# A change to a kernel

A Trainium2 kernel in Tile. Each change is traced through the code before it is run; then its result is given, and at the end why.

## The inputs

From the reference program:

~~~python
D_MODEL = 1024
BATCH = 1
SEQ = 1024
DEPTH = 2
N_MIXERS = 2
HG_HEADS = 8
HG_DK = D_MODEL // HG_HEADS
HG_DV = D_MODEL // HG_HEADS
HG_KDIM = HG_HEADS * HG_DK
HG_VDIM = HG_HEADS * HG_DV
HG_CHUNK = 64
N_HGRN = (DEPTH + 1) // 2
LRU_WIDTH = D_MODEL
LRU_BLOCKS = 4
LRU_BW = LRU_WIDTH // LRU_BLOCKS
CONV_WIDTH = 4
LRU_C = 8.0
N_LRU = DEPTH // 2
D_FF = ((8 * D_MODEL // 3 + 255) // 256) * 256
EPS = 1e-6
kernel_name = "hgrn2_rglru_interleaved_trunk"
_drawn_inputs = setup_inputs
def setup_inputs(seed: int = 0) -> dict:
    key = jax.random.key(seed)
    ks = jax.random.split(key, 24)
    f32 = jnp.float32
    D = D_MODEL
    def nrm(k, shape, fan_in):
        return jax.random.normal(k, shape, f32) * (fan_in ** -0.5)
    x = jax.random.normal(ks[0], (BATCH, SEQ, D), f32)
    norm_mix = 1.0 + 0.02 * jax.random.normal(ks[1], (DEPTH, D), f32)
    norm_ffn = 1.0 + 0.02 * jax.random.normal(ks[2], (DEPTH, D), f32)
    norm_final = 1.0 + 0.02 * jax.random.normal(ks[3], (D,), f32)
    hgrn_w_in = nrm(ks[4], (N_HGRN, D, 2 * HG_KDIM + 2 * HG_VDIM), D)
    hgrn_lb = 0.1 * jax.random.normal(ks[5], (N_HGRN + 1, HG_KDIM), f32)
    hgrn_norm = 1.0 + 0.02 * jax.random.normal(ks[6], (N_HGRN, HG_DV), f32)
    hgrn_w_out = nrm(ks[7], (N_HGRN, HG_VDIM, D), HG_VDIM)
    lru_w_in = nrm(ks[8], (N_LRU, D, 2 * LRU_WIDTH), D)
    lru_conv_w = nrm(ks[9], (N_LRU, CONV_WIDTH, LRU_WIDTH), CONV_WIDTH)
    lru_conv_b = 0.01 * jax.random.normal(ks[10], (N_LRU, LRU_WIDTH), f32)
    lru_wa = nrm(ks[11], (N_LRU, LRU_BLOCKS, LRU_BW, LRU_BW), LRU_BW)
    lru_ba = 0.01 * jax.random.normal(ks[12], (N_LRU, LRU_WIDTH), f32)
    lru_wx = nrm(ks[13], (N_LRU, LRU_BLOCKS, LRU_BW, LRU_BW), LRU_BW)
    lru_bx = 0.01 * jax.random.normal(ks[14], (N_LRU, LRU_WIDTH), f32)
    a0 = jax.random.uniform(ks[15], (N_LRU, LRU_WIDTH), f32, 0.9, 0.999)
    s = a0 ** (1.0 / LRU_C)
    lru_lambda = jnp.log(s) - jnp.log1p(-s)
    lru_w_out = nrm(ks[16], (N_LRU, LRU_WIDTH, D), LRU_WIDTH)
    ffn_w_in = nrm(ks[17], (DEPTH, D, 2 * D_FF), D)
    ffn_w_out = nrm(ks[18], (DEPTH, D_FF, D), D_FF)
    return {"x": x, "norm_mix": norm_mix, "norm_ffn": norm_ffn, "norm_final": norm_final,
            "hgrn_w_in": hgrn_w_in, "hgrn_lb": hgrn_lb, "hgrn_norm": hgrn_norm, "hgrn_w_out": hgrn_w_out,
            "lru_w_in": lru_w_in, "lru_conv_w": lru_conv_w, "lru_conv_b": lru_conv_b,
            "lru_wa": lru_wa, "lru_ba": lru_ba, "lru_wx": lru_wx, "lru_bx": lru_bx,
            "lru_lambda": lru_lambda, "lru_w_out": lru_w_out,
            "ffn_w_in": ffn_w_in, "ffn_w_out": ffn_w_out}
def setup_inputs(seed=0):
    import zlib
    import numpy as np
    out = dict(_drawn_inputs(seed))
    spreads = {}
    factors = {'norm_ffn': 2.933,
     'norm_final': 27.164,
     'hgrn_lb': 6.736,
     'hgrn_norm': 4.136,
     'lru_ba': 200.0,
     'lru_bx': 64.0,
     'lru_conv_b': 8.0,
     'lru_wa': 3.044}
    for name, (base, spread) in spreads.items():
        noise = np.random.default_rng([zlib.crc32(name.encode()), seed]).standard_normal(out[name].shape)
        drawn = base * np.exp(spread * noise) if base else spread * noise
        out[name] = __import__('jax').numpy.asarray(drawn.astype(out[name].dtype))
    for name, factor in factors.items():
        out[name] = (out[name] * factor).astype(out[name].dtype)
    return out
~~~

## The kernel

This version passes the check below. Parts that the changes do not touch are left out, as marked.

~~~python
import math
from contextlib import ExitStack
import concourse.bass as bass
import concourse.tile as tile
from concourse import mybir
from concourse.masks import make_identity
from concourse._compat import with_exitstack
F32 = mybir.dt.float32
F32R = mybir.dt.float32r
I32 = mybir.dt.int32
U8 = mybir.dt.uint8
AF = mybir.ActivationFunctionType
ALU = mybir.AluOpType
P = 128
H = 512
EPS = 1e-6
GELU_C = 0.7978845608028654
N_ST, N_OUT = 7000.0, 1500.0
BLO = "010"
DELAY = {
    "n10": (7000.0, 3000.0),
    "n11": (6400.0, 2500.0),
# ... lines 23 to 27 left out
TAILS = (1, 3)
GRP = 4
LASTO = ((0, 0), None, (1, 0), None, (0, 1), (1, 1))
G_PL = 5500.0
LATE = 1
LASTC = 2
N_F, N_G = 2000.0, 2000.0
XC = 8, 0
Q1, Q2, Q3, Q4 = 4000.0, 600.0, 9000.0, 4
W_AT = (4, 6)
AHEAD = 3
NBT = 1
BT = ("F", "slab")
WL = "01000"
G_LV, G_PK, G_PU, G_PO, LAG = 1300.0, 1000.0, 1500.0, 5500.0, 1000.0
# ... lines 43 to 66 left out
):
    nc = tc.nc
    _, S, D = x.shape
    KT = D // P
    NHALF = S // H
    CPH = H // P
    DFF = ffn_w_out.shape[1]
    NH = hgrn_w_in.shape[2] // (4 * P)
    NB = lru_wa.shape[1]
    cp = ctx.enter_context(tc.tile_pool(name="const", bufs=1))
    sp = ctx.enter_context(tc.tile_pool(name="work", bufs=2))
    ps = ctx.enter_context(tc.tile_pool(name="psum", bufs=8, space=bass.MemoryType.PSUM))
    dp = ctx.enter_context(tc.tile_pool(name="spill", bufs=1, space=bass.MemoryType.DRAM))
    keep = tc.keep_in_program_order
    fix = [True]
    def ordered(f):
        def g(*args, **kwargs):
            ins = f(*args, **kwargs)
            return keep(ins) if fix[0] else ins
        return g
# ... lines 87 to 93 left out
    BUFS = {"slab": 57, "x": 16, "raw": 6, "whi": 6, "wlo": 6, "F": 1}
    def t2k(tag, name, dtype=F32):
        return sp.tile([P, H], dtype, tag=tag, name=name, bufs=BUFS.get(tag, 2))
    def slab(name, dtype=F32):
        return t2k("slab", name, dtype)
    def psb(name):
        return ps.tile([P, H], F32, tag="p", name=name, bufs=8)
    def pe(ins):
        return keep(ins)
    ident = cp.tile([P, P], F32, name="ident")
    make_identity(nc, ident[:])
    ones = cp.tile([P, P], F32, name="ones")
    nc.vector.memset(ones[:], 1.0)
    identi = cp.tile([P, P], U8, name="identi")
    nc.vector.tensor_copy(identi[:], ident[:])
    masks = {}
    def make_mask(m):
# ... lines 111 to 125 left out
        mi = cp.tile([P, P], U8, name=f"mask{m}")
# ... lines 127 to 129 left out
    xd = {(d, half): dp.tile([P, H], F32, name=f"xd{d}_{half}") for half in range(NHALF) for d in range(KT)}
    def half_of(d, half):
        if (d, half) not in xT:
            xT[d, half] = t2k("x", f"xT{d}_{half}")
        return xT[d, half][:]
    def put_away(d, half):
        nc.sync.dma_start(xd[d, half][:], half_of(d, half))
        del xT[d, half]
    def bring_back(ds, half):
        for d in ds:
            keep(nc.sync.dma_start(half_of(d, half), xd[d, half][:]))
    xr, sq0 = {}, {}
    def load_x(half, d):
        xr[half, d] = slab(f"xr{half}_{d}")
        dma(
            xr[half, d][:].rearrange("p (c f) -> p c f", f=P),
            x[0, half * H : (half + 1) * H, d * P : (d + 1) * P].rearrange("(c p) f -> p c f", p=P),
        )
    def turn_x(half, d):
        pt = psb(f"ptx{half}_{d}")
        for i in range(CPH):
            pe(nc.tensor.transpose(pt[:, i * P : (i + 1) * P], xr[half, d][:, i * P : (i + 1) * P], ident[:]))
        return pt
    def square_x(half, d):
        sq = t2k("A" if d else "u", f"sqx{half}_{d}")
        act(sq[:], xr[half, d][:], AF.Square)
        if d:
            keep(nc.gpsimd.tensor_tensor(sq0[half][:], sq0[half][:], sq[:], ALU.add))
        else:
            sq0[half] = sq
    def factors_x(half):
        st = sp.tile([P, CPH], F32, tag="st0", name=f"st0_{half}")
        sq = sq0[half][:].rearrange("p (c f) -> p c f", f=P)
        keep(nc.vector.tensor_reduce(st[:], sq, mybir.AxisListType.X, ALU.add))
        rs = cp.tile([P, CPH], F32, name=f"rsx{half}")
        vcopy(rs[:], rsqrt(f"n0{half}", st[:], 1.0 / D, CPH))
        return rs[:]
    def split(name, src, tag="slab", lo_engine=None, kept=False):
        hi = t2k({"slab": "slab", "w": "whi"}[tag], f"hi_{name}", F32R)
        lo = t2k({"slab": "slab", "w": "wlo"}[tag], f"lo_{name}", F32R)
        act(hi[:], src, AF.Copy)
        ins = (lo_engine.tensor_tensor if lo_engine else tt)(lo[:], src, hi[:], ALU.subtract)
        if kept:
            keep(ins)
        return hi, lo
    def halves(name, src, lo_engine=None):
        hi, lo = slab(f"hi_{name}", F32R), slab(f"lo_{name}", F32R)
        act(hi[:], src, AF.Copy)
        sub = (lo_engine or nc.vector).tensor_tensor
        return (hi, lo), lambda: keep(sub(lo[:], src, hi[:], ALU.subtract))
    def load(name, src):
        raw = t2k("raw", f"raw_{name}")
        w = raw[:]
        if len(src.shape) == 3:
            w = w.rearrange("p (k f) -> p k f", k=src.shape[1])
        dma(w, src)
        return raw[:]
    def w_cols(name, w, c0, tag="w", lo_engine=None):
        src = w[:, c0 : c0 + P].rearrange("(k p) f -> p k f", p=P)
        raws = [load(f"{name}_{j}", src[:, 4 * j : 4 * j + 4, :]) for j in range(KT // 4)]
        res = []
        for j, raw in enumerate(raws):
            hi, lo = split(f"{name}_{j}", raw, tag, lo_engine)
            res += [(hi[:, k * P : (k + 1) * P], lo[:, k * P : (k + 1) * P]) for k in range(4)]
        return res
    def w_row(name, w, r, lo_engine=None, tag="w"):
        raws = [load(f"{name}_{j}", w[r : r + P, j * H : (j + 1) * H]) for j in range(D // H)]
        res = []
        for j, raw in enumerate(raws):
            hi, lo = split(f"{name}_{j}", raw, tag, lo_engine)
            res += [(hi[:, k * P : (k + 1) * P], lo[:, k * P : (k + 1) * P]) for k in range(4)]
        return res
    clock = [0.0]
    jobs, cores = [], []
    def step(c):
        try:
            c[1] = clock[0] + next(c[0])
        except StopIteration:
            (cores if c in cores else jobs).remove(c)
    def tick(ns):
        clock[0] += ns
        for c in jobs[:]:
            if c[1] <= clock[0]:
                step(c)
        for c in cores[:2]:
            if c[1] <= clock[0]:
                step(c)
    def start(gen):
        c = [gen, clock[0]]
        jobs.append(c)
        return c
    def finish(c):
        while c in jobs:
            step(c)
    def gemm(pt, ops, first=True, last=True, skip=False, ns=648):
        n = len(ops)
        for i, ((wh, wl), (xh, xl)) in enumerate(ops):
            st = (first and i == 0, last and i == n - 1)
            pe(mm(pt, wh, xh, start=st[0], stop=False, skip_group_check=skip))
            pe(mm(pt, wh, xl, start=False, stop=False, skip_group_check=skip))
            pe(mm(pt, wl, xh, start=False, stop=st[1], skip_group_check=skip))
            tick(ns)
    def rsqrt(name, src, scale, n):
        m = sp.tile([P, n], F32, tag="rs_m", name=f"rm_{name}")
        ts(m[:], src, scale, EPS, ALU.mult, ALU.add)
        yi = sp.tile([P, n], I32, tag="rs_i", name=f"ri_{name}")
        ts(yi[:], m[:].bitcast(I32), -0.5, 1597463007.0, ALU.mult, ALU.add)
        y = yi[:].bitcast(F32)
        for it in range(3):
            a = sp.tile([P, n], F32, tag="rs_a", name=f"ra_{name}_{it}")
            yn = sp.tile([P, n], F32, tag="rs_y", name=f"ry_{name}_{it}")
# ... lines 241 to 245 left out
    def norm_stats(name, half):
        acc = t2k("u", f"acc_{name}")
        act(acc[:], half_of(0, half), AF.Square)
        for d in range(1, KT):
            sq = t2k("A", f"sq_{name}_{d}")
            act(sq[:], half_of(d, half), AF.Square)
            tt(acc[:], acc[:], sq[:], ALU.add)
        yield DELAY[name][0]
        st = psb(f"st_{name}")
        for i in range(CPH):
            pe(mm(st[:, i : i + 1], acc[:, i * P : (i + 1) * P], ones[:, 0:1], start=True, stop=True))
        return rsqrt(name, st[:, :CPH], 1.0 / D, CPH)
    def row_scale(name, rs, n_bc):
        dg = sp.tile([P, CPH, P], F32, tag="slab", name=f"dg_{name}", bufs=BUFS["slab"])
# ... lines 260 to 271 left out
    def norm_half(name, wname, wi, half):
        nm = f"{name}{half}"
        rs = yield from norm_stats(nm, half)
        bc = yield from row_scale(nm, rs, DELAY[nm][1])
        hn[half] = []
        for d in range(KT):
            h = slab(f"hf_{nm}_{d}")
            stt(h[:], half_of(d, half), pc(wname, wi * KT + d), bc[:], ALU.mult, ALU.mult)
            hi, lo = split(f"hn_{nm}_{d}", h[:], lo_engine=nc.gpsimd if d % 2 else None)
            hn[half].append((hi[:], lo[:]))
            yield 0.0
    sops = {}
    def norm_strassen(name, wname, wi, half):
        nm = f"{name}{half}"
# ... lines 286 to 288 left out
        def normed(d):
            h = slab(f"hs_{nm}_{d}")
            ins = stt(h[:], half_of(d, half), pc(wname, wi * KT + d), bc[:], ALU.mult, ALU.mult)
            if half:
                keep(ins)
            put_away(d, half)
            return h
        if half == 0:
# ... lines 297 to 302 left out
            return
        b11, b21 = sops["f"][:K2], sops["f"][K2:]
        pool = nc.gpsimd.tensor_tensor
        b12, t = [], []
        def part(key, j, src, on_pool=False):
            r, low = halves(f"{key}_{nm}_{j}", src[:], nc.gpsimd if on_pool else None)
            def end():
                low()
                sops.setdefault(key, []).append(r)
            return end
        def step_22(j):
            t.append(normed(K2 + j))
            return part("22", j, t[j])
        def step_12(j):
            b12.append(normed(j))
        def step_t3(j):
            keep(tt(t[j][:], t[j][:], b12[j][:], ALU.subtract))
            return part("t3", j, t[j])
        def step_t2(j):
            keep(tt(t[j][:], t[j][:], b11[j][:], ALU.add))
            return part("t2", j, t[j])
        low = None
# ... lines 325 to 337 left out
        for j in range(K2):
            pool(b11[j][:], b12[j][:], b11[j][:], ALU.subtract)
            pool(b21[j][:], t[j][:], b21[j][:], ALU.subtract)
        for key, v in (("t1", b11), ("t4", b21)):
            for j in range(K2):
                part(key, j, v[j], key == "t4")()
                yield 0.0
    def hn_ops(ws, half):
        return list(zip(ws, hn[half]))
    def add_x(d, half, po):
        xs = half_of(d, half)
        tt(xs, xs, po[:], ALU.add)
    rates = []
    def lower_bounds():
        lbm, lb0, lb1, omlb = small("lbm"), small("lb0"), small("lb1"), small("omlb")
        tt(lbm[:], pcs("lb", 0, KT), pcs("lb", KT, KT), ALU.max)
        tt(lb0[:], pcs("lb", 0, KT), lbm[:], ALU.subtract)
        tt(lb1[:], pcs("lb", KT, KT), lbm[:], ALU.subtract)
        act(lb0[:], lb0[:], AF.Exp)
        act(lb1[:], lb1[:], AF.Exp)
        tt(lb0[:], lb0[:], lb1[:], ALU.add)
        nc.vector.reciprocal(lb0[:], lb0[:])
        tt(omlb[:], lb1[:], lb0[:], ALU.mult)
        return omlb
    def hgrn(norms, after):
        w_in, w_out = hgrn_w_in[0], hgrn_w_out[0]
        KD = NH * P
        operand, side, second, factors, raws = norms
        ws0, omlb = [], []
        ats = [sp.tile([P, CPH, P], F32, tag="slab", name=f"at{i}", bufs=BUFS["slab"]) for i in range(2)]
        n_at = [0]
        state = {}
        def core(h, half, hd, qt, ft, kt, vt, sink, flags):
# ... lines 371 to 436 left out
            pu = psb(f"pu_{nm}")
            vs = lambda c: vt[c // 2][:, (c % 2) * 2 * P + hd * P : (c % 2) * 2 * P + (hd + 1) * P]
            Ss = [state.get(h)]
            St = slab(f"S_{nm}")
            for c in range(CPH):
                pe(mm(ct(pu, c), ct(kT, c), vs(c), start=True, stop=True))
            for c in range(CPH):
                if half == NHALF - 1 and c == CPH - 1:
                    continue
                S1 = ct(St, c)
# ... lines 447 to 454 left out
            for c in range(CPH):
                pe(mm(ct(po, c), at[:, c, :], vs(c), start=True, stop=Ss[c] is None))
                if Ss[c] is not None:
                    pe(mm(ct(po, c), ct(qp, c), Ss[c], start=False, stop=True))
            sq = t2k("A", f"osq_{nm}")
            act(sq[:], po[:], AF.Square)
            ss = sp.tile([P, CPH], F32, tag="ss", name=f"ss_{nm}")
# ... lines 462 to 472 left out
            flags["tail"] = True
            yield G_PL if h == NH - 1 and half else G_PO
            while "g" not in flags:
                yield 600.0
            pt = psb(f"pt_{nm}")
# ... lines 478 to 482 left out
        def drain(n=0):
            while len(cores) > n:
                step(cores[0])
        def drain_tail(n=0):
            for c in cores[: max(len(cores) - n, 0)]:
                while c in cores and not c[2]["tail"]:
                    step(c)
        def value_split(hp, j, raw, lo_engine=None):
            hi, lo = split(f"v{hp}_{j}", raw, "w", lo_engine, bool(lo_engine))
            return [(hi[:, k * 2 * P : (k + 1) * 2 * P], lo[:, k * 2 * P : (k + 1) * 2 * P]) for k in range(2)]
        def value_weights(hp):
            raws = [value_load(hp, j) for j in range(KT // 2)]
            return [w for j, raw in enumerate(raws) for w in value_split(hp, j, raw)]
        def values_out(hp, half, c2, pv):
            vt = slab(f"vt_{hp}_{half}_{c2}")
            for cc in range(2):
                q = slice(cc * 2 * P, (cc + 1) * 2 * P)
                c = 2 * c2 + cc
                act(vt[:, q], pv[:, q], AF.Copy, scale=factors.get(factors.rs, half)[:, c : c + 1])
            return vt
        def values_start(wv):
            pvs = [psb(f"pv_0_0_{c2}") for c2 in range(CPH // 2)]
            for k in range(-AHEAD, KT):
# ... lines 506 to 518 left out
                for c in range(CPH):
                    t = slice(c * P, (c + 1) * P)
                    o = pvs[c // 2][:, (c % 2) * 2 * P : (c % 2 + 1) * 2 * P]
                    pe(mm(o, xh[:, t], wh, start=k == 0 and c % 2 == 0, stop=False, skip_group_check=True))
                    pe(mm(o, xh[:, t], wl, start=False, stop=False, skip_group_check=True))
                    pe(mm(o, xl[:, t], wh, start=False, stop=k == KT - 1, skip_group_check=True))
            return [values_out(0, 0, c2, pv) for c2, pv in enumerate(pvs)]
        def values(hp, half, wv):
            vt = []
            for c2 in range(CPH // 2):
                pv = psb(f"pv_{hp}_{half}_{c2}")
                for cc in range(2):
                    t = slice((2 * c2 + cc) * P, (2 * c2 + cc + 1) * P)
                    ops = [((xh[:, t], xl[:, t]), w) for (xh, xl), w in zip(hn[half], wv)]
                    gemm(pv[:, cc * 2 * P : (cc + 1) * 2 * P], ops, ns=327)
                if c2 == 0 and hp:
                    drain_tail(1 - half)
                vt.append(values_out(hp, half, c2, pv))
            return vt
        def unit(h, half, hd, ws, vt, sink):
            wf, wq, wg = ws
            nm = f"{h}_{half}"
            def projected(n, w, o):
                pt = psb(f"p{n}_{nm}")
                gemm(pt[:], hn_ops(w, half))
                tt(o[:], pt[:], factors.get(factors.bc, half)[:], ALU.mult)
            def silu(o, name):
                sg = t2k("A", f"sg_{name}")
                act(sg[:], o[:], AF.Sigmoid)
                tt(o[:], o[:], sg[:], ALU.mult)
                return o
# ... lines 550 to 552 left out
            ft = t2k("E", f"f_{nm}")
            if not omlb:
                omlb.append(lower_bounds())
            act(kt[:], kt[:], AF.Sigmoid, scale=-1.0)
# ... lines 557 to 563 left out
            def gate():
                gt = slab(f"g_{nm}")
                projected("g", wg, gt)
                if not late:
                    drain(1)
                flags["g"] = silu(gt, f"g{nm}")
            if not late:
                gate()
            else:
                drain(1)
            cores.append([core(h, half, hd, qt, ft, kt, vt, sink, flags), clock[0] + LAG, flags])
            return gate if late else None
        def out_w(hp, j, tag="w"):
            res = []
            for h in (2 * hp, 2 * hp + 1):
                hi, lo = split(f"ho{h}_{j}", load(f"ho{h}_{j}", w_out[h * P : (h + 1) * P, j * H : (j + 1) * H]), tag, nc.gpsimd)
                res.append((hi, lo))
            return res
        def out_half(hps, j, wss, hf):
            G = H // P
            pos = [psb(f"ho_{hps[0]}_{j * G + i}_{hf}") for i in range(G)] if len(hps) > 1 else [None] * G
            for n, (hp, ws) in enumerate(zip(hps, wss)):
                sk = sinks[2 * hp : 2 * hp + 2]
                first, end = n == 0, n == len(hps) - 1
                for i in range(G):
                    while cores and any(hf not in t for t in sk):
                        step(cores[0])
                    pos[i] = pos[i] or psb(f"ho_{hp}_{j * G + i}_{hf}")
                    q = slice(i * P, (i + 1) * P)
                    ops = [((w[0][:, q], w[1][:, q]), (t[hf][0][:], t[hf][1][:])) for w, t in zip(ws, sk)]
                    gemm(pos[i][:], ops, first, end, len(hps) > 1)
                    if end:
                        add_x(j * G + i, hf, pos[i])
        def out_pair(hp, j, ws, halves=range(NHALF)):
            for hf in halves:
                out_half([hp], j, [ws], hf)
        sinks = []
        for h in range(NH):
            if h == 2:
                rates.extend(decay_rates())
            hp, hd = h // 2, h % 2
            sink = {}
            sinks.append(sink)
            if hd == 0:
                wv = value_weights(hp) if h else []
                if h == 0:
# ... lines 610 to 617 left out
            ws = ws0 if h == 0 else []
            for n, c0 in (("f", KD), ("q", 0), ("g", 3 * KD))[len(ws) :]:
                ws.append(w_cols(f"{n}{h}", w_in, c0 + h * P, "w" if h else "slab", nc.gpsimd if h else None))
            fix[0] = False
            gates = [unit(h, 0, hd, ws, vts[0], sink)]
            if h == 0:
                while len(hn[1]) < KT:
                    step(factors.job)
                vts.append(values(hp, 1, wv))
            gates.append(unit(h, 1, hd, ws, vts[1], sink))
            for g in gates:
                if g:
                    g()
            if hd == 0 and 0 < h < NH - 2:
                for j in range(D // H):
                    out_pair(hp - 1, j, out_w(hp - 1, j))
# ... lines 634 to 663 left out
    def lru(norms, after):
        w_in, w_out = lru_w_in[0], lru_w_out[0]
        TB = lru_wa.shape[2] // P
        W = NB * TB * P
        tails, carry = {}, {}
        nhz, ncz = rates
        def conv_half(n, half, ws):
            res = []
            for i in range(TB):
# ... lines 673 to 683 left out
                if half + 1 < NHALF:
                    tails[c] = sp.tile([P, 3], F32, tag="tail", name=f"tail_{nm}")
# ... lines 686 to 688 left out
        def conv_w(n):
            return [w_cols(f"u{n * TB + i}", w_in, W + (n * TB + i) * P, "w", nc.gpsimd) for i in range(TB)]
        def gelu_w(c, tag="w"):
            return w_cols(f"y{c}", w_in, c * P, tag, nc.gpsimd)
        def gelu2(c, half, wy):
            nm = f"{c}_{half}"
            py = psb(f"py_{nm}")
            gemm(py[:], hn_ops(wy, half))
            y2 = slab(f"y2_{nm}")
            act(y2[:], py[:], AF.Square, scale=math.sqrt(0.044715))
            stt(y2[:], y2[:], 1.0, py[:], ALU.add, ALU.mult)
            act(y2[:], y2[:], AF.Tanh, scale=GELU_C)
            stt(y2[:], y2[:], 1.0, py[:], ALU.add, ALU.mult)
            return y2
        def recur(n, ucs, y2s, res, hold):
            wab = []
            for gname, w in (("a", lru_wa[0]), ("x", lru_wx[0])):
                raw = load(f"{gname}{n}", w[n].rearrange("(k p) f -> p k f", p=P))
                wab.append(split(f"{gname}{n}", raw, "w", nc.gpsimd))
            for half in range(NHALF):
                gates, ths = [], []
                for i in range(TB):
                    c = n * TB + i
                    nm = f"{c}_{half}"
                    for gi, bname in enumerate(("ba", "bx")):
                        pg = psb(f"pg{gi}_{nm}")
                        wh, wl = wab[gi]
                        cols = [slice((k * TB + i) * P, (k * TB + i + 1) * P) for k in range(TB)]
                        us = [ucs[half][k][1] for k in range(TB)]
                        gemm(
                            pg[:],
                            [((wh[:, q], wl[:, q]), (u[0][:], u[1][:])) for q, u in zip(cols, us)],
                        )
                        g = t2k("E" if gi else "B", f"gt{gi}_{nm}")
# ... lines 723 to 735 left out
                for i in range(TB):
# ... lines 737 to 747 left out
                    if half + 1 < NHALF:
                        carry[c] = sp.tile([P, 1], F32, tag="carry", name=f"carry_{nm}")
# ... lines 750 to 754 left out
        def mixed(n, i, half, y2s, res, hold):
            y2 = y2s[i, half]
            stt(y2[:], hold[i, half][:], 0.5, y2[:], ALU.mult, ALU.mult)
            res[i, half] = split(f"my{n * TB + i}_{half}", y2[:])
        def project(n, my, ws, halves=range(NHALF)):
            for d in range(KT):
                for hf in halves:
                    po = psb(f"po_l{n}_{d}_{hf}")
                    ms = [my[i, hf] for i in range(len(ws))]
                    gemm(po[:], [(w[d], (m[0][:], m[1][:])) for w, m in zip(ws, ms)])
                    add_x(d, hf, po)
        def project_w(n, tag="w"):
            return [w_row(f"lo{n}_{i}", w_out, (n * TB + i) * P, nc.gpsimd, tag) for i in range(TB)]
        finish(norms[0])
        prev = None
        for n in range(NB):
# ... lines 771 to 780 left out
                    y2s[i, 0] = gelu2(c0 + i, 0, wys[i])
                finish(norms[1])
                ucs.append(conv_half(n, 1, wu))
                y2s[0, 1] = gelu2(c0, 1, wy)
            else:
                ucs.append(conv_half(n, 1, wu))
                wys[0] = gelu_w(c0)
                if n < NB - 1:
                    for half in range(NHALF):
                        y2s[0, half] = gelu2(c0, half, wys[0])
                    ws = project_w(n - 1)
                    project(n - 1, prev, ws, [0])
                    project(n - 1, prev, ws, [1])
            my, hold = {}, {}
            if n == NB - 1:
                wl = project_w(n, "slab")
                rec = recur(n, ucs, y2s, my, hold)
                for what in LASTO:
                    if not what:
                        next(rec, None)
                        continue
                    i, half = what
                    wys[i] = wys.get(i) or gelu_w(c0 + i)
                    y2s[what] = gelu2(c0 + i, half, wys[i])
                    if what in hold:
                        mixed(n, i, half, y2s, my, hold)
                next(rec, None)
                break
            for half in recur(n, ucs, y2s, my, hold):
                for i in range(1, TB):
                    if (i, half) in y2s:
                        continue
                    wys[i] = wys.get(i) or gelu_w(c0 + i)
                    y2s[i, half] = gelu2(c0 + i, half, wys[i])
                    mixed(n, i, half, y2s, my, hold)
            if n < NB - 1:
                prev = my
        ws = project_w(NB - 2)
        project(NB - 2, prev, ws, [0])
        project(NB - 1, my, wl, [0])
        n0 = start(after(0))
        for d0 in range(0, KT, GRP):
            pos = [psb(f"po_l_{d0 + i}_1") for i in range(GRP)]
            for part, m, w in ((0, prev, ws), (1, my, wl)):
                for i in range(GRP):
                    ops = [(wt[d0 + i], (m[k, 1][0][:], m[k, 1][1][:])) for k, wt in enumerate(w)]
                    gemm(pos[i][:], ops, part == 0, part == 1, True)
            for i in range(GRP):
                add_x(d0 + i, 1, pos[i])
        return [n0, start(after(1))]
    def ffn(l, norms, after):
        w_in, w_out = ffn_w_in[l], ffn_w_out[l]
        NF = DFF // P
        K2 = KT // 2
        add = nc.gpsimd.tensor_tensor
        spilled = lambda n: [dp.tile([P, H], F32, name=f"{n}d{l}_{j}") for j in range(NF // 2)]
        hd = {k: spilled(f"h{k}") for k in ("b11", "b21", "b22", "t1", "t2", "t3", "t4")}
        wd = {k: spilled(f"w{k}") for k in ("s1", "s2", "s3", "s4")}
        def products(pts, name, srcs, op, first=True, w_lo=None):
            ws = [split(f"{name}_{i}", src, "w", w_lo) for i, src in enumerate(srcs)]
            for k in range(K2):
                q = slice(k * P, (k + 1) * P)
                while len(sops.get(op, ())) <= k:
                    step(norms[1])
                for pt, (hi, lo) in zip(pts, ws):
                    xh, xl = sops[op][k]
                    gemm(pt[:], [((hi[:, q], lo[:, q]), (xh[:], xl[:]))], first and k == 0, True, True)
        def product(pt, name, src, op, first=True):
            products([pt], name, [src], op, first)
        def quarter(f, up, j):
            src = w_in[j * D // 2 : (j + 1) * D // 2, up * DFF + f * P : up * DFF + (f + 1) * P]
            return load(f"fi{l}_{f}_{up}_{j}", src.rearrange("(k p) f -> p k f", p=P))
        def begin(f, c11=None):
            nm = f"{l}_{f}"
            c11 = c11 or t2k("x", f"c11_{nm}")
            a11, a12 = quarter(f, 0, 0), quarter(f, 0, 1)
            pa, pb = psb(f"pa_{nm}"), psb(f"pb_{nm}")
            w_lo = nc.gpsimd if f < 3 and BLO[f] == "1" else None
            products([pa], f"a11_{nm}", [a11], "11", True, w_lo)
            products([pb], f"a12_{nm}", [a12], "21", True, w_lo)
            act(c11[:], pa[:], AF.Copy)
            tt(c11[:], c11[:], pb[:], ALU.add)
            act(c11[:], c11[:], AF.Silu)
            return a11, a12, pa, c11
        def sums(f, a11, a12):
            a21, a22 = quarter(f, 1, 0), quarter(f, 1, 1)
            s1, s2 = t2k("D", f"s1_{l}_{f}")[:], t2k("E", f"s2_{l}_{f}")[:]
            add(s1, a21, a22, ALU.add)
            add(s2, s1, a11, ALU.subtract)
            add(a12, a12, s2, ALU.subtract)
            add(a11, a11, a21, ALU.subtract)
            return s1, s2, a11, a12, a22
        hidden, later = {}, []
        def spill(where, t):
            nc.sync.dma_start(where[:], t)
        def store(f, half, t):
            key = f"b{f % 2 + 1}{2 - half}"
            hidden[f, half] = t
            if key != "b12":
                spill(hd[key][f // 2], t[:])
            if (f ^ 1, half ^ 1) in hidden and len([k for k in hidden if k[0] // 2 == f // 2]) == 4:
                later.append((x_sums, f // 2))
        def x_sums(j):
            b12, b11, b22, b21 = [hidden.pop((f, half))[:] for f in (2 * j, 2 * j + 1) for half in range(2)]
            add(b11, b12, b11, ALU.subtract)
            spill(hd["t1"][j], b11)
            add(b12, b22, b12, ALU.subtract)
            spill(hd["t3"][j], b12)
            add(b22, b22, b11, ALU.subtract)
            spill(hd["t2"][j], b22)
            add(b21, b21, b22, ALU.subtract)
            spill(hd["t4"][j], b21)
        def w_sums(j):
            a = {}
            for r in range(2):
                for c in range(2):
                    a[r, c] = t2k("x", f"da{l}_{j}_{r}{c}")
                    src = w_out[(2 * j + c) * P : (2 * j + c + 1) * P, r * H : (r + 1) * H]
                    nc.sync.dma_start(a[r, c][:], src)
            a11, a12, a21, a22 = [a[k][:] for k in ((0, 0), (0, 1), (1, 0), (1, 1))]
            add(a22, a21, a22, ALU.add)
            spill(wd["s1"][j], a22)
            add(a21, a11, a21, ALU.subtract)
            spill(wd["s3"][j], a21)
            add(a11, a22, a11, ALU.subtract)
            spill(wd["s2"][j], a11)
            add(a12, a12, a11, ALU.subtract)
            spill(wd["s4"][j], a12)
        def sums_due():
            while later:
                f, j = later.pop(0)
                f(j)
        def rest(f, a11, a12, pa, c11, then=None):
            nm = f"{l}_{f}"
            s1, s2, s3, s4, a22 = sums(f, a11, a12)
            if then:
                then()
            pc_, pd = psb(f"pc_{nm}"), psb(f"pd_{nm}")
            product(pa, f"s2_{nm}", s2, "t2", False)
            sums_due()
            u2 = t2k("x", f"u2_{nm}")
            act(u2[:], pa[:], AF.Copy)
            product(pc_, f"s1_{nm}", s1, "t1")
            product(pa, f"s3_{nm}", s3, "t3", False)
            u3 = t2k("u", f"u3_{nm}")
            act(u3[:], pa[:], AF.Copy)
            c22 = t2k("u", f"c22_{nm}")
            tt(c22[:], u3[:], pc_[:], ALU.add)
            product(pd, f"a22_{nm}", a22, "t4")
            tt(u3[:], u3[:], pd[:], ALU.subtract)
            tt(c11[:], c11[:], u3[:], ALU.mult)
            store(f, 0, c11)
            product(pc_, f"s4_{nm}", s4, "22", False)
            tt(u2[:], u2[:], pc_[:], ALU.add)
            act(u2[:], u2[:], AF.Silu)
            tt(u2[:], u2[:], c22[:], ALU.mult)
            store(f, 1, u2)
        def rest_pair(begun):
            F2 = range(len(begun))
            ss = [sums(f, *begun[f][:2]) for f in F2]
            banks = lambda n: [psb(f"{n}_{l}_{f}") for f in F2]
            col = lambda i: [t[i] for t in ss]
            p3, p7 = banks("p3"), banks("p7")
            products(p3, f"s4_{l}", col(3), "22", True, WLO[0])
            products(p7, f"s3_{l}", col(2), "t3", True, WLO[1])
            pas = [b[2] for b in begun]
            products(pas, f"s2_{l}", col(1), "t2", False, WLO[2])
            u2, u3 = [], []
            for f in F2:
                u2.append(t2k("x", f"u2_{l}_{f}"))
                u3.append(t2k("u", f"u3_{l}_{f}"))
                act(u2[f][:], pas[f][:], AF.Copy)
                tt(u3[f][:], u2[f][:], p7[f][:], ALU.add)
                tt(u2[f][:], u2[f][:], p3[f][:], ALU.add)
            p5, p4 = banks("p5"), banks("p4")
            products(p5, f"s1_{l}", col(0), "t1", True, WLO[3])
            for f in F2:
                tt(u2[f][:], u2[f][:], p5[f][:], ALU.add)
                act(u2[f][:], u2[f][:], AF.Silu)
                c22 = t2k("x", f"c22_{l}_{f}")
                tt(c22[:], u3[f][:], p5[f][:], ALU.add)
                tt(c22[:], c22[:], u2[f][:], ALU.mult)
                store(f, 1, c22)
            products(p4, f"a22_{l}", col(4), "t4", True, WLO[4])
            for f in F2:
                c11 = begun[f][3]
                tt(u3[f][:], u3[f][:], p4[f][:], ALU.subtract)
                tt(c11[:], c11[:], u3[f][:], ALU.mult)
                store(f, 0, c11)
        NJ, DG, TAIL = NF // 2, KT // 2, TAILS[l]
        sub, plus = ALU.subtract, ALU.add
        def fetch(name, src, tag="slab"):
            t = t2k(tag, f"ld_{name}")
            keep(nc.sync.dma_start(t[:], src))
            return t[:]
        def w_part(name, f, cols, tag="slab"):
            return fetch(name, w_out[f * P : (f + 1) * P, cols * H : (cols + 1) * H], tag)
        def pair(name, wsrc, xsrc, w_lo, tag):
            w = split(f"w{name}", wsrc, tag, w_lo)
            return w, split(f"x{name}", xsrc)
        def mul(pt, ops, first=False, tiles=range(DG), c=slice(0, H)):
            (wh, wl), (xh, xl) = ops
            for i in tiles:
                q = slice(i * P, (i + 1) * P)
                gemm(pt[i][:, c], [((wh[:, q], wl[:, q]), (xh[:, c], xl[:, c]))], first, True, True, c_ns(c))
        def c_ns(c):
            return 648.0 * (c.stop - c.start) / H
        def loads(r, j):
            nm = f"{l}_{r}_{j}"
            top, bot = 2 * j, 2 * j + 1
            if r == 0:
                tag = "x" if j < 2 else "raw" if j < 3 else "slab"
                a11, b11 = w_part(f"a11{nm}", top, 0, tag), fetch(f"b11{nm}", hd["b11"][j][:], tag)
                return a11, b11, w_part(f"a12{nm}", bot, 0, tag), fetch(f"b21{nm}", hd["b21"][j][:], tag)
            if r == 3:
                return w_part(f"a22{nm}", bot, 1), fetch(f"t4{nm}", hd["t4"][j][:])
            keys = (("s2", "t2"), ("s1", "t1")) if r == 1 else (("s3", "t3"), ("s4", "b22"))
            return [fetch(f"{k}{nm}", d[k][j][:]) for ks in keys for k, d in zip(ks, (wd, hd))]
        def items(n, r, j, ld):
            nm = f"{l}_{r}_{j}"
            tag = "w" if r == 0 and j < 2 else "slab"
            first = pair(f"1{nm}", ld[0], ld[1], None if n < 4 else nc.gpsimd, tag)
            return first, pair(f"2{nm}", ld[2], ld[3], None, tag) if len(ld) > 2 else None
        def close_a(r):
            for i in range(DG):
                d, half = [(i, 1), (i, 0), (DG + i, 0), (DG + i, 1)][r]
                add_x(d, half, pa[i])
        def close_b(r):
            for i in range(DG):
                d, half = [(i, 1), (DG + i, 0), (i, 0)][r]
                add_x(d, half, pb[i])
        seq = [(r, j) for r in range(4) for j in range(NJ)]
        lds, its = {}, {}
        backs = {(0, 6): [(0, 1)], (1, 6): [(0, 0), (DG, 0)], (3, 4): [(DG, 1)]}
        def ahead(n, n_ld):
            for m in range(n_ld + 1):
                if n + m < len(seq) and n + m not in lds:
                    for d, half in backs.get(seq[n + m], ()):
                        bring_back(range(d, d + DG), half)
                    lds[n + m] = loads(*seq[n + m])
            if n < len(seq) and n not in its:
                its[n] = items(n, *seq[n], lds[n])
        WLO = [nc.gpsimd if c == "1" else None for c in WL]
        finish(norms[0])
        ex = [t2k(BT[i], f"c11_{l}_{2 + i}") for i in range(NBT)]
        begun = [begin(0), begin(1)] + [begin(2 + i, ex[i]) for i in range(NBT)]
        finish(norms[1])
        rest_pair(begun[:2])
        for f in range(2, 2 + NBT):
            rest(f, quarter(f, 0, 0), quarter(f, 0, 1), *begun[f][2:])
        made = []
        for f in range(2 + NBT, NF - 1):
            if f % 2 or f in (4, 8):
                later.append((w_sums, len(made)))
                made.append(f)
            rest(f, *begin(f))
        b0 = begin(NF - 1)
        for n in range(2):
            lds[n] = loads(*seq[n])
        rest(NF - 1, *b0, lambda: lds.update({2: loads(*seq[2])}))
        for n in range(2):
            its[n] = items(n, *seq[n], lds[n])
        sops.clear()
        pa, pb = [[psb(f"p{n}_{l}_{i}") for i in range(DG)] for n in "ab"]
        res = []
        late = None
        ahead(0, 3)
        for n, (r, j) in enumerate(seq):
            ahead(n + 1, 3)
            ahead(n + 2, 3)
            if n == 5:
                sums_due()
            for m in (3, 4, 5) if r == 3 else ():
                ahead(n + m, 1)
            ia, ib = its[n]
            if n < len(seq) - TAIL:
                mul(pa, ia, n == 0)
            elif n == len(seq) - 1:
                NC = CPH // LASTC if l else CPH
                if l:
                    final_squares(1, range(DG), 0, CPH)
                for c0 in range(0, CPH, NC):
                    c = slice(c0 * P, (c0 + NC) * P)
                    for i in range(DG):
                        for m in range(TAIL):
                            mul(pa, its[n - TAIL + 1 + m][0], tiles=[i], c=c)
                        if l:
                            xs = half_of(DG + i, 1)[:, c]
                            tt(xs, xs, pa[i][:, c], ALU.add)
                    if l:
                        res.append(start(after(1, c0, NC, DG)))
            if late:
                rb, jb, ops = late
                mul(pb, ops, rb < 2 and jb == 0)
                if jb == NJ - 1:
                    close_b(rb)
                    if rb == 2:
                        res.append(start(after(0)))
            late = ib and (r, j, ib)
            if j == NJ - 1 and (l == 0 or r < 3):
                close_a(r)
        return res if l else res + [start(after(1))]
    accs = {}
    def final_squares(half, ds, c0, n):
        q = slice(c0 * P, (c0 + n) * P)
        if half not in accs:
            accs[half] = t2k("u", f"accf{half}")
        acc = accs[half][:, q]
        for d in ds:
            xs = half_of(d, half)[:, q]
            if d == 0:
                act(acc, xs, AF.Square)
            else:
                sq = t2k("A", f"sqf{half}_{d}_{c0}")[:, : n * P]
                act(sq, xs, AF.Square)
                if d == KT - 1:
                    accs[half, c0] = sq
                else:
                    tt(acc, acc, sq, ALU.add)
        for d in ds:
            xs = half_of(d, half)[:, q]
            act(xs, xs, AF.Copy, scale=pc("fin", d))
    def final(half, c0=0, n=CPH, first=0):
        nm = f"fin{half}_{c0}"
        final_squares(half, range(first, KT), c0, n)
        yield N_ST if half == 0 else N_F
        st = psb(f"st_{nm}")
        for i in range(n):
            t = slice((c0 + i) * P, (c0 + i + 1) * P)
            pe(mm(st[:, i : i + 1], accs[half][:, t], ones[:, 0:1], start=True, stop=False))
            sq = accs[half, c0][:, i * P : (i + 1) * P]
            pe(mm(st[:, i : i + 1], sq, ones[:, 0:1], start=False, stop=True))
        rs = rsqrt(nm, st[:, :n], 1.0 / D, n)
        if half:
            yield N_G
        for i in range(n):
            t0 = half * H + (c0 + i) * P
            for g in range(KT // 4):
                pt = psb(f"pt{nm}_{i}_{g}")
                for j in range(4):
                    xs = half_of(4 * g + j, half)[:, (c0 + i) * P : (c0 + i + 1) * P]
                    pe(nc.tensor.transpose(pt[:, j * P : (j + 1) * P], xs, ident[:]))
                ot = slab(f"ot{nm}_{i}_{g}")
                if g % 2 and (half == 0 or c0):
                    ts(ot[:], pt[:], rs[:, i : i + 1], None, ALU.mult)
                else:
                    act(ot[:], pt[:], AF.Copy, scale=rs[:, i : i + 1])
                nc.sync.dma_start(out[0, t0 : t0 + P, g * H : (g + 1) * H], ot[:])
            if half == 0:
                yield N_OUT
    phases = [
        (hgrn, lambda hf: norm_strassen("n1", "ffn", 0, hf)),
        (lambda n, ah: ffn(0, n, ah), lambda hf: norm_half("n2", "mix", 1, hf)),
        (lru, lambda hf: norm_strassen("n3", "ffn", 1, hf)),
        (lambda n, ah: ffn(1, n, ah), final),
    ]
    vecs = [
        ("ffn", norm_ffn.rearrange("l (k p) -> (l k) p", p=P)),
        ("fin", norm_final.rearrange("(k p) -> k p", p=P)),
        ("lb", hgrn_lb.rearrange("l (k p) -> (l k) p", p=P)),
        ("hn", hgrn_norm.rearrange("l (k p) -> (l k) p", p=P)),
        ("cw", lru_conv_w.rearrange("j l (k p) -> (j l k) p", p=P)),
        ("cb", lru_conv_b.rearrange("l (k p) -> (l k) p", p=P)),
        ("ba", lru_ba.rearrange("l (k p) -> (l k) p", p=P)),
        ("bx", lru_bx.rearrange("l (k p) -> (l k) p", p=P)),
        ("lam", lru_lambda.rearrange("l (k p) -> (l k) p", p=P)),
    ]
    mix_rows = t2k("A", "mix_rows")[: 2 * KT, :P]
    dma(mix_rows, norm_mix.rearrange("l (k p) -> (l k) p", p=P))
    mix = cp.tile([P, 2 * KT], F32, name="mix")
    nrows = sum(v.shape[0] for _, v in vecs)
    prm = cp.tile([P, nrows], F32, name="prm")
    col = {"mix": 0}
    def load_rows():
        r0 = 0
        for name, v in vecs:
            dma(rows[r0 : r0 + v.shape[0], :], v)
            col[name] = r0
            r0 += v.shape[0]
    def turn_rows(o, src, n):
        pt = psb("prm_ps")
        pe(nc.tensor.transpose(pt[:, :n], src[:n, :], ident[:n, :n]))
        vcopy(o[:, :n], pt[:, :n])
    def pc(name, i):
        t = mix if name == "mix" else prm
        return t[:, col[name] + i : col[name] + i + 1]
    def pcs(name, i, n):
        return prm[:, col[name] + i : col[name] + i + n]
    def small(name, n=KT):
        return cp.tile([P, n], F32, name=name)
    def value_load(hp, j):
        src = hgrn_w_in[0][:, 2 * NH * P + hp * 2 * P : 2 * NH * P + (hp + 1) * 2 * P]
        return load(f"v{hp}_{j}", src.rearrange("(k p) f -> p k f", p=P)[:, 2 * j : 2 * j + 2, :])
    class factors:
        rs, bc, job = {}, {}, None
        @staticmethod
        def get(which, half):
            while half not in which:
                step(factors.job)
            return which[half]
    hn.update({0: [], 1: []})
    def operand(half, d):
        pt = turn_x(half, d)
        hi, lo = slab(f"hi_x{half}_{d}", F32R), slab(f"lo_x{half}_{d}", F32R)
        act(hi[:], pt[:], AF.Copy, scale=pc("mix", d))
        stt(lo[:], pt[:], pc("mix", d), hi[:], ALU.mult, ALU.subtract)
        if d % 8 < XC[half]:
            vcopy(half_of(d, half), pt[:])
        else:
            act(half_of(d, half), pt[:], AF.Copy)
        hn[half].append((hi[:], lo[:]))
    def scales(half, n_bc):
        factors.rs[half] = factors_x(half)
        bc = yield from row_scale(f"n0{half}", factors.rs[half], n_bc)
        factors.bc[half] = slab(f"bc0_{half}")
        act(factors.bc[half][:], bc[:], AF.Copy)
    first_scales = scales(0, 0.0)
    def side(k):
        if k < 4:
            square_x(0, 2 * k)
            square_x(0, 2 * k + 1)
        else:
            square_x(1, 2 * k - 8)
            square_x(1, 2 * k - 7)
        if k == 5:
            next(first_scales)
    def second():
        yield Q1
        next(first_scales, None)
        turn_rows(prm, rows, nrows)
        for d in range(KT):
            operand(1, d)
            yield Q2
            if d == Q4:
                last = scales(1, 0.0)
                next(last)
        yield Q3
        next(last, None)
    raws = []
    for d in range(KT):
        load_x(0, d)
        if d % 2 == 0:
            raws.append(value_load(0, d // 2))
    rows = t2k("F", "rows")[:, :P]
    for d in range(KT):
        load_x(1, d)
    load_rows()
    turn_rows(mix, mix_rows, 2 * KT)
    norms = [operand, side, second, factors, raws]
    for ph, ah in phases:
        norms = ph(norms, ah)
    for n in norms:
        finish(n)
_INS = [
    "x", "norm_mix", "norm_ffn", "norm_final", "hgrn_w_in", "hgrn_lb", "hgrn_norm", "hgrn_w_out",
    "lru_w_in", "lru_conv_w", "lru_conv_b", "lru_wa", "lru_ba", "lru_wx", "lru_bx", "lru_lambda",
    "lru_w_out", "ffn_w_in", "ffn_w_out",
]
_OUTS = [((1, 1024, 1024), "float32")]
def kernel(**inputs):
    import numpy as _np
    import concourse.bacc as _bacc
    import concourse.tile as _tile
    from concourse import mybir as _mybir
# ... lines 1245 to 1247 left out
    for name in _INS:
        a = _np.ascontiguousarray(inputs[name])
        arrays[f"in_{name}_dram"] = a
        args.append(nc.dram_tensor(f"in_{name}_dram", a.shape, _mybir.dt.from_np(a.dtype), kind="ExternalInput").ap())
    for i, (shape, dtype) in enumerate(_OUTS):
        dt = _mybir.dt.from_np(_np.dtype(dtype))
        args.append(nc.dram_tensor(f"out_{i}_dram", shape, dt, kind="ExternalOutput").ap())
# ... lines 1255 to 1259 left out
~~~

## The check

Each version is built for the chip and then run in the instruction-level simulator with its race detector on. The run must end, and the outputs must be finite and agree with the reference within bounds. A version can fail by a data race, a semaphore race, a deadlock, NaN or inf, wrong values, a read of memory that it has not written, or a refusal by the build. The simulator fills memory that was never written with NaN and refuses most reads of bytes that still belong to an earlier tile. Tile gives a tile its slot at its first write; tiles of one tag take their slots in the order in which the code first writes them, while other ready work may be reordered; a deadlock over slots is found when the kernel is built. The race detector takes semaphore waits and drains, with what follows from them, as order. Queue order serves between TensorE's matmuls and transposes, except in the row-tile case below; on another engine it does not order a compute instruction's write after an earlier compute instruction's read, whatever the distance. It also counts as data races, when nothing orders them, two engines on one PSUM bank and 32-partition quadrant, reads included; two matmuls from different row tiles of one tiling mode into one bank and quadrant; and two Pool instructions in which different Q7 cores both read or both write the same 16 partitions, the cores being counted from each operand's start partition. A wait on an engine's compute instruction covers its earlier compute instructions. Most reads of SBUF or PSUM bytes last written under another tensor's name are refused, padding included.

## Change 1, to the kernel above

~~~diff
--- before.py
+++ after.py
@@ -973,7 +973,7 @@
             t = t2k(tag, f"ld_{name}")
             keep(nc.sync.dma_start(t[:], src))
             return t[:]
-        def w_part(name, f, cols, tag="slab"):
+        def w_part(name, f, cols, tag="raw"):
             return fetch(name, w_out[f * P : (f + 1) * P, cols * H : (cols + 1) * H], tag)
         def pair(name, wsrc, xsrc, w_lo, tag):
             w = split(f"w{name}", wsrc, tag, w_lo)
@@ -989,13 +989,13 @@
             nm = f"{l}_{r}_{j}"
             top, bot = 2 * j, 2 * j + 1
             if r == 0:
-                tag = "x" if j < 2 else "raw" if j < 3 else "slab"
-                a11, b11 = w_part(f"a11{nm}", top, 0, tag), fetch(f"b11{nm}", hd["b11"][j][:], tag)
-                return a11, b11, w_part(f"a12{nm}", bot, 0, tag), fetch(f"b21{nm}", hd["b21"][j][:], tag)
+                tags = ("x", "x") if j < 2 else ("raw", "raw") if j < 3 else ("raw", "slab")
+                a11, b11 = w_part(f"a11{nm}", top, 0, tags[0]), fetch(f"b11{nm}", hd["b11"][j][:], tags[1])
+                return a11, b11, w_part(f"a12{nm}", bot, 0, tags[0]), fetch(f"b21{nm}", hd["b21"][j][:], tags[1])
             if r == 3:
                 return w_part(f"a22{nm}", bot, 1), fetch(f"t4{nm}", hd["t4"][j][:])
             keys = (("s2", "t2"), ("s1", "t1")) if r == 1 else (("s3", "t3"), ("s4", "b22"))
-            return [fetch(f"{k}{nm}", d[k][j][:]) for ks in keys for k, d in zip(ks, (wd, hd))]
+            return [fetch(f"{k}{nm}", d[k][j][:], t) for ks in keys for k, d, t in zip(ks, (wd, hd), ("raw", "slab"))]
         def items(n, r, j, ld):
             nm = f"{l}_{r}_{j}"
             tag = "w" if r == 0 and j < 2 else "slab"
@@ -1013,13 +1013,13 @@
         lds, its = {}, {}
         backs = {(0, 6): [(0, 1)], (1, 6): [(0, 0), (DG, 0)], (3, 4): [(DG, 1)]}
         def ahead(n, n_ld):
-            for m in range(n_ld + 1):
-                if n + m < len(seq) and n + m not in lds:
-                    for d, half in backs.get(seq[n + m], ()):
+            if n in lds and n not in its:
+                its[n] = items(n, *seq[n], lds[n])
+            for m in range(n + 1, min(n + n_ld + 1, len(seq))):
+                if m not in lds:
+                    for d, half in backs.get(seq[m], ()):
                         bring_back(range(d, d + DG), half)
-                    lds[n + m] = loads(*seq[n + m])
-            if n < len(seq) and n not in its:
-                its[n] = items(n, *seq[n], lds[n])
+                    lds[m] = loads(*seq[m])
         WLO = [nc.gpsimd if c == "1" else None for c in WL]
         finish(norms[0])
         ex = [t2k(BT[i], f"c11_{l}_{2 + i}") for i in range(NBT)]
@@ -1044,9 +1044,7 @@
         pa, pb = [[psb(f"p{n}_{l}_{i}") for i in range(DG)] for n in "ab"]
         res = []
         late = None
-        ahead(0, 3)
         for n, (r, j) in enumerate(seq):
-            ahead(n + 1, 3)
             ahead(n + 2, 3)
             if n == 5:
                 sums_due()
~~~

### Trace

1. The diff, hunk by hunk.
 - `w_part` default tag goes from "slab" to "raw". Pool `work`, [P, 512] F32; "raw" has 6 slots, "slab" 57.
 - `loads`: for r == 0 and j >= 3 the weight parts go to "raw" and the `hd` parts stay "slab"; j < 3 keeps its tags. For r == 1 and 2 the `wd` fetches go to "raw", the `hd` fetches to "slab". For r == 3 the weight goes to "raw" by default.
 - `ahead` now builds `its[n]` first, only if `n in lds`, then loads n+1 to n+n_ld. It no longer loads n itself.
 - The calls `ahead(0, 3)` before the loop and `ahead(n + 1, 3)` within it are removed.

2. Sizes. D_FF is (2730 + 255) // 256 * 256 = 11 * 256 = 2816, so NF = 22, NJ = 11 and `seq` has 44 entries. r = 0 is n 0 to 10, r = 1 is 11 to 21, r = 2 is 22 to 32, r = 3 is 33 to 43.

3. Does every index exist when read? Before the loop, `lds[n] = loads(*seq[n])` for n 0 and 1, the `then` lambda makes lds[2], and its[0], its[1] are built.
 - n = 0: `ahead(2, 3)` builds its[2] and loads 3, 4, 5. its[0] is then read.
 - n = 1: `ahead(3, 3)` builds its[3] and loads 6.
 - n = 20: builds its[22] and loads 25.
 - n = 33: `ahead(35, 3)` finds its[35], or makes it, and loads 36 to 38 where absent. Then `ahead(36, 1)`, `ahead(37, 1)` and `ahead(38, 1)` build 36, 37, 38 and load up to 39.
 - n = 38: `ahead(43, 1)` builds its[43]; the range from 44 to min(45, 44) is empty.
 - n = 43: `ahead(45, 3)` sees 45 not in lds and an empty range.
 The new guard `n in lds` never skips an item that is needed, because each needed n was loaded before the loop, by an earlier iteration or by an earlier call. No KeyError arises. The tail's `its[n - TAIL + 1 + m]`, at most 41 to 43, exists too.

4. Could six "raw" slots deadlock? Entering the loop, the last raw tiles are a11, a12, a21, a22 of `rest(NF - 1, ...)` and the four of load 2. The latter four are placed as before. Their splits are its[2].
 - n = 0: its[2] is traced first, so all readers of load 2's four raws are already written. Readers of a11 to a22 are in `begin` and in `sums` and `products` of `rest`, also already written. Loads 3, 4, 5 take 2 raws each, six in all. Load 3 can reuse the slots of a21 and a22; loads 4 and 5 wait for its[2]'s splits.
 - n = 1: its[3] is traced, then load 6 needs two slots, those of load 3. Live with unwritten readers: loads 4, 5, 6, which is 6.
 - Middle, n = 12: its[14], then load 17. Live: 15, 16, 17, six again.
 - n = 30: its[32], then load 33 would already exist from n = 28; load 35 is added. Loads in r = 3 need one raw each, so pressure drops.
 Here the reorder matters: with the old order, load m would be traced before its[m-3], leaving eight raws live in six slots. The line `if n in lds and n not in its:` placed ahead of the load loop closes this.

5. Does that wait cross the kept DMA order? `fetch` does `keep(nc.sync.dma_start(...))`, so a blocked raw load also holds later fetches and `bring_back`. The blocked load depends on `split` in its[m-3]: an `act` Copy and a subtract, both traced earlier. These need the data of load m-3, which is earlier on the queue, and slab slots. So everything awaited precedes the waiter in code order, provided the slab and x counts fit.

6. Slabs. An item with two pairs takes 8 slabs, 4 for items 0 and 1, whose weights go to "w". At its[n+2], `late` holds 4 of item n-1, items n, n+1, n+2 hold 24, and loads n+3 to n+5 now hold 2 each, 6: together 34 of 57. Previously the loads held 4 each, 12. In r = 3 an item takes 4: items n to n+5 are 24, the load n+6 one slab, and `late` from r = 2 up to 4 at the boundary. `norm_half` jobs started by `after(0)` add up to 16 retained and a few passing: 24 + 1 + 4 + 16 + 3 is 48. The slab demand per position is no greater than before, as the set of items alive is unchanged and the raw parts left. Some slab use on the boundary depends on generator timing, but the move only lowers it.

7. The x tag. Does `bring_back` move relative to releases? Load 6 with back (0, 1) was formerly made at n = 1 by `ahead(3, 3)`, and still is. Load 17 comes at n = 12 by `ahead(14, 3)` and load 37 at n = 32 by `ahead(34, 3)`, as before. Loads 0 and 1 keep ("x", "x"). The x sequence is the same, and `close_a(0)` at n = 10 finds its tiles brought back at n = 1. The difference is that its[3] precedes load 6 now, as its[14] does load 17 and its[34] load 37, which only lets earlier raws go sooner.

8. Are the spilled DRAM tiles written before the loads read them? The w_sums list takes f = 3, 4, 5, 7, 8, 9, 11, 13, 15, 17, 19, eleven entries, each run by the next `sums_due()` in `rest`. So `wd` is complete before the loop. x_sums(10) is pending until `if n == 5: sums_due()`. At n = 5 `ahead(7, 3)` loads up to 10, all r = 0, reading only b11 and b21, which `store` spilled. But x_sums rewrites b11's SBUF tile after that spill, which is a tracked dependence. Load 11, the first to read t2, comes at n = 6; t2[10] is read by load 21 at n = 16. No stale read.

9. Is each fetched source paired with the right name? `zip(ks, (wd, hd), ("raw", "slab"))` gives (s2, wd, raw), (t2, hd, slab), then (s1, wd, raw), (t1, hd, slab); for r = 2, s3, t3, s4, b22. Order of the list stays ld[0] weight, ld[1] hidden, ld[2], ld[3]. For r == 0 the evaluation a11, b11, a12, b21 is unchanged, with `tags[0]` for weights and `tags[1]` for hidden. Values are identical.

10. Operand legality. The raw tiles are F32 SBUF tiles of [128, 512], the same shape and dtype as slabs. ACT and Pool or VectorE read them in `split`; none of them lies in PSUM, so the Pool limit the Trainium skill gives on PSUM is not touched. The hi and lo outputs keep tags "w" or "slab". All operands start at partition 0, so Pool cores read only their own partitions.

11. Raw reuse after the FFN. `lru` loads raws by `w_cols` and `load` after `ffn(0)` returns, when every `its` has been traced, so all raw readers precede them. The started jobs, `norm_half` and `final`, take "slab", "u", "A" and small tags, in the printed lines no raw. For WAR, a DMA into a raw slot follows ACT and Pool or VectorE readers through Tile's releases, whose semaphores are automatic.

12. Parts of `row_scale` and `rsqrt` are left out, but the diff does not alter their calls or tags.

13. Weighing. No index, value or operand fault turned up. The riskiest new access is load m's raw write with exactly six of six slots taken; building its[m-3] before the load loop in `ahead` closes it. The slab load falls, and the x order is the same. The forecast is that it passes, with slot deadlock as the leftover risk because the margin in "raw" is zero.

Verdict before the run: it passes the check (chance of passing: 88 in 100).

### Result

The version passed the check. It also gave the right result on a Trainium2 chip.

## Why change 1 passed

A near version deadlocked:

~~~text
DeadlockException: Deadlock detected!
Tile ld_a110_0_4_9893 (needed by I-9894, InstDMACopy from kernel.py::974) is waiting for a slot of tag 'raw' of pool 'work' (bufs=6); all of that tag's slots are held by ld_a110_0_2_9742, ld_a110_0_3_9885, ld_a120_0_2_9746, ld_a120_0_3_9889, ld_b110_0_2_9744, ld_b210_0_2_9748.
If the tiles on a line above must be live at the same time, raise bufs= for their tag or give some of them another tag.
  line 1255, in kernel: with _tile.TileContext(nc) as tc:
~~~

From that version to this one:

~~~diff
--- before.py
+++ after.py
@@ -1014,11 +1014,11 @@
         backs = {(0, 6): [(0, 1)], (1, 6): [(0, 0), (DG, 0)], (3, 4): [(DG, 1)]}
         def ahead(n, n_ld):
-            for m in range(n_ld + 1):
-                if n + m < len(seq) and n + m not in lds:
-                    for d, half in backs.get(seq[n + m], ()):
+            if n in lds and n not in its:
+                its[n] = items(n, *seq[n], lds[n])
+            for m in range(n + 1, min(n + n_ld + 1, len(seq))):
+                if m not in lds:
+                    for d, half in backs.get(seq[m], ()):
                         bring_back(range(d, d + DG), half)
-                    lds[n + m] = loads(*seq[n + m])
-            if n < len(seq) and n not in its:
-                its[n] = items(n, *seq[n], lds[n])
+                    lds[m] = loads(*seq[m])
         WLO = [nc.gpsimd if c == "1" else None for c in WL]
         finish(norms[0])
@@ -1045,7 +1045,5 @@
         res = []
         late = None
-        ahead(0, 3)
         for n, (r, j) in enumerate(seq):
-            ahead(n + 1, 3)
             ahead(n + 2, 3)
             if n == 5:
~~~

The change moves weight parts into `"raw"`, which has 6 slots. What keeps it sound is `if n in lds and n not in its:` standing before the load loop of `ahead`, together with the removal of `ahead(n + 1, 3)`. At n = 0, `ahead(2, 3)` writes its[2], which reads load 2's four raw tiles, before loads 3, 4 and 5 ask for two each: six. Later, its[n + 2] comes before load n + 5, so again three loads hold six.

The near version's order was load 3 in `ahead(0, 3)`, then load 4 in `ahead(1, 3)`, with its[2] only in `ahead(2, 3)`. The message shows this: `ld_a110_0_4` waits while four tiles of load 2 and two of load 3 hold all six slots, whose releasing readers are still to come in code order. By the code both edits are needed: either one alone still writes load 4 before its[2] (not run).

The deciding rule, first writes of one tag in code order, is the check's, and it acts here through the kept DMA order of step 5: load 4's `"slab"` fetches stand behind its blocked raw fetch, and the `"slab"` tiles of its[2] come after them; the message confirms the slot count. In the starting kernel the same early loads were safe because loads with j >= 3 used `"slab"` (57). The near version was refused at build, so it had no program.

The trace in hindsight. The forecast was right. Step 4 decided it, and its eight raws in six slots for the old order recounts correctly: 4 + 2 + 2 at the first block, four loads of two later. One statement there is likely false: "Load 3 can reuse the slots of a21 and a22". By code order a21 and a11 free first and go to load 2 with the two spare slots, which leaves a22 and a12 for load 3; nothing depends on it. Steps 3, 6, 7 and 8 recount correctly. Step 12 names left-out lines and rests nothing on them. The result settles the doubt about zero margin in `"raw"`.

To carry over. When prefetched tiles move to a tag with few slots, count per trip the tiles already first written whose last reader is not yet written, prologue included, and, where the DMAs are kept in order and the reader's outputs share a tag with the loads, check that the releasing reader is written before the next load that needs a slot.
